# A change to a kernel

A Trainium2 kernel in raw Bass. Each change is traced through the code before it is run; then its result is given, and at the end why.

## The inputs

From the reference program:

~~~python
D_MODEL = 1024
BATCH = 1
SEQ = 256
DEPTH = 2
N_A = DEPTH // 2
N_B = DEPTH - N_A
H_A = 16
NOPE_A = 64
ROPE_A = 32
V_A = 64
Q_LORA = 768
KV_LORA = 256
WIDTH_A = H_A * V_A
QBLOCK = 128
H_B = 16
HD_B = 64
WIDTH_B = H_B * HD_B
MOBA_BLOCK = 256
MOBA_TOPK = 3
QCHUNK = 8
THETA = 10000.0
LN_EPS = 1e-5
RMS_EPS = 1e-6
ALPHA = (2 * DEPTH) ** 0.25
BETA = (8 * DEPTH) ** (-0.25)
DEPTH_2 = 1
EPS = 1e-6
GRID_W = 64
D_MIX = D_MODEL
GLA_HEADS = 4
GLA_DK = 64
GLA_DV = 128
GLA_KEY_WIDTH = GLA_HEADS * GLA_DK
GLA_WIDTH = GLA_HEADS * GLA_DV
GLA_GATE_RANK = 16
GLA_GATE_NORM = 16.0
GLA_CHUNK = 64
ATT_HEADS = 8
ATT_KV_HEADS = 2
ATT_HEAD_DIM = 64
ATT_WIDTH = ATT_HEADS * ATT_HEAD_DIM
ATT_KV_WIDTH = ATT_KV_HEADS * ATT_HEAD_DIM
Q_BLOCK = 128
ROPE_THETA = 10000.0
N_GROUPS = 8
EXPERTS_PER_GROUP = 8
N_EXPERTS = N_GROUPS * EXPERTS_PER_GROUP
TOP_K = 2
D_EXPERT = 512
MOE_BLOCK = 128
D_IN = 2336
_drawn_inputs = setup_inputs
def setup_inputs(seed=0):
    out = dict(first_inputs(seed))
    for name, value in second_inputs(seed + 1).items():
        if name != "x":
            out[name + "_2"] = value
    return out
def setup_inputs(seed=0):
    import zlib
    import numpy as np
    out = dict(_drawn_inputs(seed))
    spreads = {}
    factors = {'mla_q_norm': 8.0,
     'mla_kv_norm': 8.0,
     'gla_up_fwd_bias_2': 3.324,
     'gla_up_bwd_bias_2': 2.951,
     'gla_out_gain_2': 6.815,
     'q_norm_gain_2': 3.028,
     'k_norm_gain_2': 4.171,
     'att_out_gain_2': 3.177,
     'norm2_gain_2': 2.891,
     'b_group_2': 6.954,
     'b_expert_2': 8.0,
     'final_gain_2': 2.834}
    for name, (base, spread) in spreads.items():
        noise = np.random.default_rng([zlib.crc32(name.encode()), seed]).standard_normal(out[name].shape)
        drawn = base * np.exp(spread * noise) if base else spread * noise
        out[name] = __import__('jax').numpy.asarray(drawn.astype(out[name].dtype))
    for name, factor in factors.items():
        out[name] = (out[name] * factor).astype(out[name].dtype)
    return out
~~~

## The kernel

This version passes the check below. Parts that the changes do not touch are left out, as marked.

~~~python
from contextlib import ExitStack
import numpy as np
import concourse.bass as bass
from concourse import mybir
ALU = mybir.AluOpType
ACT = mybir.ActivationFunctionType
AX = mybir.AxisListType
F32 = mybir.dt.float32
F32R = mybir.dt.float32r
BF16 = mybir.dt.bfloat16
I32 = mybir.dt.int32
P = 128
D = 1024
SEQ = 256
TILES = SEQ // P
KD = D // P
# ... lines 17 to 34 left out
SLOTS = 32
GROUP = 4
ROUNDS = NE // GROUP
PASSES = SEQ // SLOTS
BIG = 1e30
RING = 6
FRONT = 4
FRONT_SLOT = (4, 0, 2, 3)
SLOT = 4096
LAG = 2
BLOCKS = (
# ... lines 46 to 69 left out
JOB = {job: n for n, job in enumerate(JOBS)}
def block_of(job):
    name, b, _ = job
    first = min(i for i, x in enumerate(BLOCKS) if x[0] == name)
    if (name, b) == ("moba_w_kv", 3):
        return first + 7
    return first if name == "mla_w_ukv" else first + b
LAST_JOB = [max(n for n, job in enumerate(JOBS) if block_of(job) == b) for b in range(len(BLOCKS))]
# ... lines 78 to 93 left out
for _n, (_name, _w) in enumerate((("mla", 4), ("ln0t0", 1), ("ln0t1", 1), ("ln1t0", 1), ("ln1t1", 1),
# ... lines 95 to 102 left out
def shape_constants():
# ... lines 104 to 121 left out
    src, dst = i[:, None], i[None, :]
# ... lines 123 to 125 left out
    out = {
# ... lines 127 to 136 left out
        "iota": np.tile(np.arange(1, SLOTS + 1), (P, 1)),
# ... lines 138 to 146 left out
def build(nc, t):
    where, const_cols = const_layout()
    with ExitStack() as ctx:
# ... lines 150 to 153 left out
        bank = [ctx.enter_context(nc.psum_tensor(f"bank{i}", [P, 512], F32)) for i in range(8)]
# ... lines 155 to 167 left out
        ring = sb("ring", [P, RING, SLOT])
        ring_lo = shared("ring_lo", [P, RING, SLOT], ring_at)
        consts = sb("consts", [P, const_cols])
        res = sb("res", [P, TILES, D])
# ... lines 172 to 174 left out
        expert_area = nc.alloc_sbuf_tensor_at("expert_area", [P, KD * SEQ], F32, offset=xt_at)
# ... lines 176 to 179 left out
        gate = within_spare("gate", [P, TILES, D], 0)
# ... lines 181 to 184 left out
        pair_probs_t = [within_spare(f"pair_probs_t{n}", [P, 512], at) for n, at in enumerate((3072, 3584, SLOT + 2752, SLOT + 3264))]
        latent_row = within_spare("latent_row", [P, D], 3072)
# ... lines 187 to 194 left out
        wide = sb("wide", [P, TILES, D])
        mixed_lo = shared("mixed_lo", [P, TILES, D], wide_at)
        val_at = aligned()
        val = sb("val", [P, TILES, D])
        stage_at = aligned()
        stage = sb("stage", [P, 4, 512])
        early_down = nc.alloc_sbuf_tensor_at("early_down", [P, SLOT], F32, offset=val_at)
# ... lines 202 to 208 left out
        values_hi = [shared(f"values_hi{n}", [P, SLOT // 2], at) for n, at in enumerate((qk_at, val_at))]
        stage_hi = [shared(f"stage_hi{n}", [P, SLOT // 2], at) for n, at in enumerate((qk_at + 4 * 6144, stage_at))]
        latents_hi = [shared(f"latents_hi{n}", [P, SLOT // 2], at) for n, at in enumerate((wide_at, spare_at + 8192))]
# ... lines 212 to 241 left out
        q_in = qk[:, 4608:5632].rearrange("p (d a s) -> p d a s", d=2, a=2)
        k_out = qk[:, 5632:6656].rearrange("p (t d n) -> p t d n", t=2, d=2)
        gla_t = qk[:, 6656:7680].rearrange("p (c s) -> p c s", c=4)
        z_t = qk[:, 7680:7936]
        gla_qk = stage[:, 0:2, :]
        decay = stage[:, 2:4, :]
        state = stage.rearrange("p n (a e) -> p n a e", a=2)
        state_b = val[:, :, 512:1024].rearrange("p t (a e) -> p t a e", a=2)
        att_q = gate[:, :, 512:1024]
        key_rows = wide[:, :, 0:320]
        k_padded = gate[:, :, 512:1024]
        group_probs_t = [probs_t.rearrange("p a b -> p (a b)"), tmp[:, 0, 0:512]]
        up_w = probs[0:33, 2:4, :].rearrange("p a b -> p (a b)")
        masked = wide[:, :, 512:1024]
        masked_back = tmp[:, :, 0:512]
        final_row = tmp[:, 1, :]
        extra = qk.rearrange("p (m n) -> p m n", m=2)
        picked = expert_area[:, 0:1024].rearrange("p (c s) -> p c s", c=KD)
        weighted = expert_area[:, 1280:1536].rearrange("p (t s) -> p t s", t=2)
        back = expert_area[:, 1536:1792]
        picked_pairs = expert_area[:, 0:1024].rearrange("p (c s) -> p c s", c=2 * KD)
# ... lines 263 to 273 stand in the diff
        top1, best1, top1_negative, top2, best2, ratio = (small[:, a:a + 2] for a in (168, 170, 172, 174, 176, 178))
        share, share1, share2 = (small[:, a:a + 2] for a in (180, 182, 184))
        logits = small[:, 0:2 * (NG + NE)].rearrange("p (t n) -> p t n", t=TILES)
        routing = tmp[:, 0, :].rearrange("p (t n) -> p t n", t=TILES)
        g_work, g_low = routing[:, :, 0:NG], routing[:, :, NG:2 * NG]
        work1, hot1, second, work2, chosen, part2 = (routing[:, :, a:a + NE] for a in (16, 80, 144, 208, 272, 336))
        q_scale = small[:, 192:194]
        logit_bank = bank[6:8]
        ranks_in = [bank[6][:, P:P + NE], bank[2][:, 0:NE]]
        counts_in = bank[3][:, 0:NE]
        routed = wide.rearrange("p t (c k) -> p t c k", c=KD)
        last_weighted = tmp[:, 0, 0:4 * P].rearrange("p (e t s) -> p e t s", e=2, t=TILES)
        last_back = tmp[:, 0, 4 * P:8 * P]
        first_stream = tmp[:, 1, :].rearrange("p (c s) -> p c s", c=KD)
        last_out = [weighted.rearrange("p t s -> p (t s)"), onehot.rearrange("p t s -> p (t s)")]
        final_sum = [[bank[4], bank[5]], [bank[6], bank[7]]]
        final_gain = early_down[0:1, 0:D]
        idle_bank = bank[1]
        hidden_in = bank[2][:, 0:2 * P]
        hidden_pair_in = [hidden_in, bank[0][:, 0:2 * P]]
        first_set = ring[:, 0:4, :].rearrange("p (m k) n -> p m (k n)", m=2)
        weight_sets = [first_set, second_set]
        back_in, down_in = bank[3][:, 0:2 * P], bank[3][:, 2 * P:4 * P]
# ... lines 297 to 378 left out
        gate_up_landed = [sem(f"gate_up_landed{i}") for i in range(2)]
        down_landed = [sem(f"down_landed{i}") for i in range(2)]
# ... lines 381 to 386 left out
        silu_done = sem("silu_done")
        hidden_ready = sem("hidden_ready")
        hidden_t_ready = sem("hidden_t_ready")
        down_in_psum = sem("down_in_psum")
# ... lines 391 to 463 left out
        def piece_of(b, piece):
            size = BLOCKS[b][1] // 2 * BLOCKS[b][3]
            k = 2 * SPLIT.index(b) + piece + 4
            if BLOCKS[b][0] == "mla_w_ukv":
                at = slice(1024 * piece, 1024 * piece + 1024)
                w, lo = (a[:, slot_of(b), :].rearrange("p (c n) -> p c n", c=2)[:, :, at] for a in (ring, ring_lo))
                return k, w, lo, hi_of(b, piece).rearrange("p (c n) -> p c n", c=2)
            at = slice(size * piece, size * (piece + 1))
            return k, ring[:, slot_of(b), at], ring_lo[:, slot_of(b), at], hi_of(b, piece)
        def quarter_of(i, b=0):
            at = slice(1024 * i, 1024 * i + 1024)
            return ring[:, slot_of(b), at], ring_lo[:, slot_of(b), at], ring_lo[:, (5, 1)[b], at]
# ... lines 476 to 492 left out
        def _(sp):
# ... lines 494 to 496 left out
            for i in range(4):
                if i < 3:
                    part = (slice(0, 256), slice(256, 512), slice(512, D))[i]
# ... lines 500 to 502 left out
            def load_small():
                for at, src in ((slice(0, Q_LORA), t["mla_q_norm"]), (slice(Q_LORA, D), t["mla_kv_norm"])):
# ... lines 505 to 528 left out
            for b, (name, kc, first, n) in enumerate(BLOCKS):
# ... lines 530 to 534 left out
                src = (w if name == "moba_w_kv" else w[0])[:, first:first + n].rearrange("(c p) n -> p c n", p=P)
                dst = ring[:, slot_of(b), 0:kc * n].rearrange("p (c n) -> p c n", c=kc)
                sp.dma_start(dst, src).then_inc(block_landed[b % FRONT], 16)
                if b == 13:
                    load_router()
                if b == 2:
                    load_small()
                    sp.dma_start(consts[:, P:], t["consts"][:, P:]).then_inc(consts_landed, 16)
            def gate_or_up(name, e, dst, signal):
                src = t[name][0, bass.ds(e, 1)].rearrange("e (p c) f -> p (e c f)", c=KD)
                sp.dma_start(dst, src).then_inc(signal, 16)
            def down(e, dst, signal):
                src = t["w_down_2"][0, bass.ds(e, 1)].rearrange("e (p k) n -> p (e k n)", k=4)
                sp.dma_start(dst, src).then_inc(signal, 16)
            def load_expert(e, parity, gate_up_free, down_free):
                gate_up_free()
                for k, name in enumerate(("w_gate_2", "w_up_2")):
                    gate_or_up(name, e, ring[:, 2 * parity + k, :], gate_up_landed[parity])
                down_free()
                down(e, ring[:, 4 + parity, :], down_landed[parity])
            def load_pair(e, q, frees):
                for name, k, free in (("w_gate_2", 0, frees[0]), ("w_up_2", 1, frees[1])):
# ... lines 557 to 565 stand in the diff
                return lambda: sp.wait_ge(hidden_in_psum, count)
            def down_taken(count):
                return lambda: sp.wait_ge(down_in_psum, count)
            def load_further_experts(first, rounds, before=0):
                with sp.Fori(0, rounds) as r:
                    for i in range(GROUP):
                        taken = before + first + GROUP * r + (GROUP - 1 + i)
                        load_expert(GROUP * r + (first + GROUP + i), i % 2, hidden_taken(taken), down_taken(taken))
            def load_further_pairs(first, rounds):
                with sp.Fori(0, rounds) as r:
# ... lines 576 to 583 stand in the diff
                hidden_taken(e - 1)()
                for half in range(2):
                    at = slice(4 * half, 4 * half + 4)
                    for k, name in enumerate(("w_gate_2", "w_up_2")):
                        src = t[name][0, e].rearrange("(p c) f -> p c f", c=KD)
                        sp.dma_start(gate_up[:, k, at], src[:, at]).then_inc(last_gate_up_landed[half], 16)
                down_taken(e - 1)()
                src = t["w_down_2"][0, e].rearrange("(p k) n -> p (k n)", k=4)
                for n, ks in enumerate(LAST_DOWN):
                    at = slice(D * ks[0], D * (ks[-1] + 1))
                    sp.dma_start(ring[:, 5, at], src[:, at]).then_inc(last_down_landed[n], 16)
            def load_late_down(n):
                if n == 0:
                    sp.wait_ge(logits_in_psum, 1)
                if n % 2:
                    sp.wait_ge(res_kept, n + 1)
                    sp.wait_ge(routed_ready, n // 2 + 1)
                if n == 2:
                    sp.wait_ge(gates_ready, 1)
                src = t["w_down_2"][0, 3].rearrange("(p k) n -> p k n", k=4)
                sp.dma_start(late_down[n], src[:, n, :]).then_inc(first_down_landed[3], 16)
            def load_first_experts():
                projected("w_in_2", 3)
                gate_or_up("w_gate_2", 0, ring[:, 0, :], first_gate_up_landed[0])
                projected("w_in_2", 4)
                down(0, ring[:, 2, :], first_down_landed[0])
                sp.wait_ge(decay_in_psum, 2)
                sp.wait_ge(gqa_ready, 2)
                gate_or_up("w_up_2", 3, spare[:, 1, :], first_gate_up_landed[3])
                sp.wait_ge(gla_intra, 2)
                down(2, early_down[:], first_down_landed[2])
                gate_or_up("w_up_2", 1, extra[:, 1, :], first_gate_up_landed[1])
                sp.wait_ge(scores_in_psum, UNIT0["g"] + UNITS_G)
                gate_or_up("w_gate_2", 1, extra[:, 0, :], first_gate_up_landed[1])
                sp.wait_ge(gla_gated, 2)
                sp.wait_ge(out_in_psum, OUT0["g"] + TILES)
                gate_or_up("w_gate_2", 3, spare[:, 0, :], first_gate_up_landed[3])
                projected("w_out_2", 0)
                down(1, ring[:, 5, :], first_down_landed[1])
                gate_or_up("w_gate_2", 2, ring[:, 3, :], first_gate_up_landed[2])
                load_late_down(0)
                projected("w_out_2", 1)
                gate_or_up("w_up_2", 0, ring[:, 1, :], first_gate_up_landed[0])
                gate_or_up("w_up_2", 2, ring[:, 4, :], first_gate_up_landed[2])
# ... lines 628 to 630 left out
            for part in range(4):
                if part < 3:
                    sp.wait_ge(first_part_used, part + 1)
                else:
                    hidden_taken(1)()
                at = slice(1024 * part, 1024 * part + 1024)
                for k, name in enumerate(("w_gate_2", "w_up_2")):
                    sp.dma_start(ring[:, k, at], t[name][0, 4].rearrange("(p c) f -> p (c f)", c=KD)[:, at]).then_inc(
                        second_gate_up_landed[0], 16)
                if part == 2:
                    load_late_down(2)
            down_taken(1)()
            down(5, ring[:, 2, :], second_down_landed[1])
            hidden_taken(2)()
            for k, name in enumerate(("w_gate_2", "w_up_2")):
                gate_or_up(name, 6, extra[:, k, :], second_gate_up_landed[2])
            down_taken(2)()
            down(4, ring[:, 5, :], second_down_landed[0])
            hidden_taken(3)()
            for k, name in enumerate(("w_gate_2", "w_up_2")):
                gate_or_up(name, 5, ring[:, 3 + k, :], second_gate_up_landed[1])
            down_taken(3)()
            down(6, early_down[:], second_down_landed[2])
            hidden_taken(4)()
            for k, name in enumerate(("w_gate_2", "w_up_2")):
                gate_or_up(name, 7, spare[:, k, :], second_gate_up_landed[3])
            down_taken(5)()
            down(7, ring[:, 5, :], second_down_landed[3])
# ... lines 659 to 670 stand in the diff
            most = sp.value_load(largest[0:1, 0:1], min_val=0, max_val=SEQ)
            with sp.If(most > SLOTS):
                with sp.Fori(1, PASSES) as p:
                    for e in range(GROUP):
                        load_expert(e, e % 2, hidden_taken(NE * p + (e - 1)), down_taken(NE * p + (e - 1)))
                    load_further_experts(0, ROUNDS - 1, NE * p)
            for n, (tile, at) in enumerate(((0, 0), (0, 512), (1, 512))):
                half = slice(at, at + 512)
                sp.wait_ge(out_ready, n + 1)
                sp.dma_start(t["out"][0, tile * P:(tile + 1) * P, half], wide[:, tile, half]).then_inc(out_stored, 16)
            sp.wait_ge(out_stored, 16 * 4)
        @block.gpsimd
        def _(pool):
            def scale_gla_heads(r, n):
                pool.wait_ge(rsqrt_done, n + 1)
                for tile in range(TILES):
                    o = wide[:, tile, 0:512]
                    o3 = o.rearrange("p (h d) -> p h d", h=4)
                    nc.gpsimd.tensor_tensor(o3, o3, r[:, 4 * tile:4 * tile + 4].rearrange(
                        "p (h a) -> p h a", a=1).to_broadcast([P, 4, GDV]), ALU.mult).then_inc(gla_normed, 1)
# ... lines 691 to 707 left out
            def queries_in():
# ... lines 709 to 711 left out
                for n, (tile, way) in enumerate([(i, j) for i in range(TILES) for j in range(2)]):
# ... lines 713 to 733 left out
        def _(act):
# ... lines 735 to 774 left out
            def split_hi(b, piece, chunks=range(4)):
                k, w, _, hi = piece_of(b, piece)
                if piece == 0 and chunks[0] == 0:
# ... lines 778 to 783 left out
                else:
                    n, first_gain = BLOCKS[b][3], WEIGHT_GAIN[BLOCKS[b][0]] + 4 * piece
                    for c in chunks:
                        gain = gain_cols[:, first_gain + c:first_gain + c + 1]
                        last = nc.scalar.mul(hi[:, n * c:n * c + n], w[:, n * c:n * c + n], gain)
                if chunks[-1] == 3:
# ... lines 790 to 840 left out
            for n, job in enumerate([("mla_w_uq", b, tile) for b in range(4) for tile in range(TILES)]):
# ... lines 842 to 852 left out
            for n, job in enumerate([("mla_w_ukv", b, tile) for b in range(4) for tile in range(TILES)]):
# ... lines 854 to 882 left out
            def softmax_pairs(kind):
                for p in range(PAIRS):
                    if kind == "b" and 12 <= p < 14:
                        for chunks in (range(2), range(2, 4)):
                            split_hi(block_of(("w_in_2", 0, 0)), p - 12, chunks)
# ... lines 888 to 947 left out
            for n, (b, tile) in enumerate([(b, tile) for b in range(2) for tile in range(TILES)]):
# ... lines 949 to 973 left out
            for k, (w, b) in enumerate((("gla_up_fwd_2", "gla_up_fwd_bias_2"), ("gla_up_bwd_2", "gla_up_bwd_bias_2"))):
# ... lines 975 to 1045 left out
            for tile in range(TILES):
                act.wait_ge(proj_in_sbuf, JOB["w_out_2", 1, tile] + 1)
                squares(res[:, tile, :], 186 + tile, unused).then_inc(sumsq_done, 1)
# ... lines 1049 to 1059 left out
            def silu_gate(n, i, of=0):
                act.wait_ge(hidden_in_psum, GROUP * n + (i + 1))
                nc.scalar.activation(act_g_pair[of], hidden_pair_in[of][:, 0:P], ACT.Silu).then_inc(silu_done, 1)
            def drain_down(n, i):
                act.wait_ge(down_in_psum, GROUP * n + (i + 1))
                nc.scalar.copy(expert_out[SLOTS * i:SLOTS * i + SLOTS, 0:256], down_in[0:32, :])
                nc.scalar.copy(expert_out[SLOTS * i:SLOTS * i + SLOTS, 256:512],
                               down_in[32:64, :]).then_inc(down_drained_act, 1)
# ... lines 1068 to 1073 left out
            with act.Fori(2, ROUNDS - 1) as r:
                for q in range(2):
                    for parity in range(2):
                        silu_gate(r, 2 * q + parity, parity)
                    for parity in range(2):
                        drain_down(r, 2 * q + parity)
# ... lines 1080 to 1082 left out
            for i in range(GROUP):
# ... lines 1084 to 1086 left out
                else:
                    act.wait_ge(down_in_psum, NE - GROUP + i + 1)
                    nc.scalar.copy(last_out[i - 2][0:64, :], down_in[0:64, :]).then_inc(down_drained_act, 1)
            with act.If(most > SLOTS):
# ... lines 1091 to 1093 left out
            for tile in range(TILES):
# ... lines 1095 to 1097 left out
                for half in range(2):
                    k = 2 * tile + half
                    last = nc.scalar.activation(expert_area[:, 512 * k:512 * k + 512], final_sum[tile][half][:],
# ... lines 1101 to 1108 left out
        def _(dve):
# ... lines 1110 to 1146 left out
            def split_lo(b, pieces=(0, 1), chunks=range(4)):
                for piece in pieces:
# ... lines 1149 to 1151 left out
                    if BLOCKS[b][0] not in WEIGHT_GAIN:
                        if len(chunks) < 4:
                            at = slice(n * chunks[0], n * (chunks[-1] + 1))
                            w, lo, hi = w[:, at], lo[:, at], hi[:, at]
                        last = nc.vector.tensor_tensor(lo, w, hi.bitcast(F32), ALU.subtract)
                    else:
                        first_gain = WEIGHT_GAIN[BLOCKS[b][0]] + 4 * piece
                        for c in chunks:
# ... lines 1160 to 1163 left out
                    if chunks[-1] == 3:
                        last.then_inc(split_ready, 1)
            def mix_lo(tile):
                for half in range(2):
                    n = tr[0]
                    dve.wait_ge(x_hi_drained, 16 + 2 * tile + half + 1)
                    chunks = slice(4 * half, 4 * half + 4)
                    dst = mixed_lo[:, tile, 512 * half:512 * half + 512].rearrange("p (c s) -> p c s", s=P)
                    nc.vector.tensor_tensor(dst, tr_bank[n % 2][:].rearrange("p (c s) -> p c s", s=P),
                                            xt_hi[:, chunks, tile * P:tile * P + P].bitcast(F32),
# ... lines 1174 to 1218 left out
            for tile in range(TILES):
                if tile == 0:
                    dve.wait_ge(latent_row_landed, 32)
                for n, at in enumerate((slice(0, Q_LORA), slice(Q_LORA, D))):
# ... lines 1223 to 1342 left out
            def attention_pairs(kind, beside=(), first=0):
                for step in range(PAIRS + 2):
                    if first <= step < PAIRS:
# ... lines 1346 to 1385 left out
            attention_pairs("a", first=2)
            def ask_norm1(tile):
                rs, column = f"norm1t{tile}", 18 + tile
                dve.wait_ge(sumsq_done, 2 + tile + 1)
                ask(rs, nc.vector.tensor_scalar(variances(rs), small[:, column:column + 1], 1 / D, RMS_EPS,
# ... lines 1391 to 1414 left out
            def output_side(layer, name, first, second):
# ... lines 1416 to 1420 left out
                first()
# ... lines 1422 to 1533 left out
            for tile in range(TILES):
                at = slice(HD * tile, HD * tile + HD)
                for x, heads, first, k in ((att_q[:, tile, :], QH, 0, 0), (att_kv[:, tile, 0:128], KVH, QH, 2)):
                    x3 = x.rearrange("p (h d) -> p h d", h=heads)
                    link(nc.vector.tensor_tensor(x3, x3, r[:, 10 * tile + first:10 * tile + first + heads].rearrange(
# ... lines 1539 to 1545 left out
            for n, (tile, way) in enumerate([(i, j) for i in range(TILES) for j in range(2)]):
# ... lines 1547 to 1614 left out
            def first_out_lo(*chunks):
                return lambda: split_lo(first_out, (1,), chunks)
# ... lines 1617 to 1635 left out
            def ask_norm2(tile):
                dve.wait_ge(sumsq_done, 4 + tile + 1)
                ask(f"norm2t{tile}", nc.vector.tensor_scalar(variances(f"norm2t{tile}"), small[:, 186 + tile:187 + tile],
                                                             1 / D, RMS_EPS, ALU.mult, ALU.add))
# ... lines 1640 to 1676 left out
            def onehot_of(r, tile):
                nc.vector.tensor_tensor(
                    onehot[:, tile, :].rearrange("p (e s) -> p e s", e=GROUP),
                    const("iota").rearrange("p (e s) -> p e s", e=1).to_broadcast([P, GROUP, SLOTS]),
                    rank[:, tile, bass.ds(GROUP * r, GROUP)].rearrange("p (e s) -> p e s", s=1).to_broadcast(
                        [P, GROUP, SLOTS]), ALU.is_equal).then_inc(onehot_ready, 1)
# ... lines 1683 to 1698 left out
            onehot_of(0, 1)
            def onehots(r):
                for tile in range(TILES):
                    onehot_of(r, tile)
            def weights(r, n):
                dve.wait_ge(onehot_ready, 3 * n + 2)
                for tile in range(TILES):
                    last = nc.vector.tensor_tensor(
                        weighted[:, tile, :].rearrange("p (e s) -> p e s", e=GROUP),
                        onehot[:, tile, :].rearrange("p (e s) -> p e s", e=GROUP),
                        gates[:, tile, bass.ds(GROUP * r, GROUP)].rearrange("p (e s) -> p e s", s=1).to_broadcast(
                            [P, GROUP, SLOTS]), ALU.mult)
                last.then_inc(onehot_ready, 1)
            def take_picked(n):
                for half in range(2):
                    dve.wait_ge(picked_in_psum, 2 * n + (half + 1))
                    gains = pick_gain[:, 4 * half:4 * half + 4].rearrange("p (c a) -> p c a", a=1)
                    nc.vector.tensor_tensor(picked[:, 4 * half:4 * half + 4, :],
                                            bank[half][:].rearrange("p (c s) -> p c s", c=4),
                                            gains.to_broadcast([P, 4, P]), ALU.mult).then_inc(picked_ready, 1)
# ... lines 1719 to 1732 stand in the diff
                nc.vector.tensor_copy(expert_out[SLOTS * i:SLOTS * i + SLOTS, 768:1024],
                                      down_in[96:128, :]).then_inc(down_drained_dve, 1)
            def expert_round(r, n, following=True, taken=False):
                if not taken:
                    weights(r, n)
                    take_picked(n)
                if following:
                    dve.wait_ge(onehot_ready, 3 * n + 3)
                    onehots(r + 1)
                take_back(n)
                for i in range(GROUP):
                    hidden_of(GROUP * n + i)
                    drain_down(n, i)
            def take_picked_pairs(n):
                for half in range(2):
                    dve.wait_ge(picked_in_psum, 2 * n + (half + 1))
                    gains = pair_gain[:, 8 * half:8 * half + 8].rearrange("p (c a) -> p c a", a=1)
                    nc.vector.tensor_tensor(picked_pairs[:, 8 * half:8 * half + 8, :],
                                            bank[half][:].rearrange("p (c s) -> p c s", c=8),
                                            gains.to_broadcast([P, 8, 64]), ALU.mult).then_inc(picked_ready, 1)
            def paired_round(r):
                weights(r, r)
                take_picked_pairs(r)
                dve.wait_ge(onehot_ready, 3 * r + 3)
                onehots(r + 1)
# ... lines 1758 to 1764 stand in the diff
                weights(n, n)
                dve.wait_ge(onehot_ready, 3 * n + 3)
                for e in range(2):
                    slots = slice(P - SLOTS * (2 - e), P - SLOTS * (1 - e))
                    for tile in range(TILES):
                        last = nc.vector.tensor_copy(
                            last_weighted[:, e, tile, :].rearrange("p (j s) -> p j s", j=4),
                            weighted[:, tile, slots].rearrange("p (j s) -> p j s", j=1).to_broadcast([P, 4, SLOTS]))
                last.then_inc(last_weighted_ready, 1)
                take_picked(n)
                take_back(n)
                for i in range(GROUP):
                    hidden_of(GROUP * n + i)
                    if i == 0:
                        dve.wait_ge(last_back_in_psum, 1)
                        nc.vector.tensor_copy(last_back, bank[0][:]).then_inc(last_back_ready, 1)
                    if i < 2:
                        drain_down(n, i)
                        dve.wait_ge(row_in_psum, i + 1)
                        nc.vector.tensor_copy(final_row[:, 512 * i:512 * i + 512], idle_bank[:]).then_inc(row_ready, 1)
                    else:
                        dve.wait_ge(down_in_psum, GROUP * n + i + 1)
                        nc.vector.tensor_copy(last_out[i - 2][64:P, :], down_in[64:P, :]).then_inc(down_drained_dve, 1)
            take_picked(0)
            dve.wait_ge(total_in_psum, 1)
            link(nc.vector.tensor_reduce(small[:, 190:191], counts_in, AX.X, ALU.max))
            nc.vector.tensor_copy(largest[:], small[:, 190:191]).then_inc(routing_ready, 1)
            dve.wait_ge(gates_exp, 2)
            link(nc.vector.scalar_tensor_tensor(share, ratio, 1.0, g_sum, ALU.add, ALU.mult))
            link(nc.vector.reciprocal(share1, share))
            link(nc.vector.tensor_tensor(share2, share1, ratio, ALU.mult))
            for tile in range(TILES):
                at = slice(tile, tile + 1)
                last = nc.vector.tensor_scalar(part2[:, tile, :], work2[:, tile, :], best2[:, at], share2[:, at],
                                               ALU.is_equal, ALU.mult)
            link(last)
            for tile in range(TILES):
                last = nc.vector.scalar_tensor_tensor(gates[:, tile, :], hot1[:, tile, :], share1[:, tile:tile + 1],
                                                      part2[:, tile, :], ALU.mult, ALU.add)
            last.then_inc(gates_ready, 1)
            dve.wait_ge(gates_ready, 1)
# ... lines 1806 to 1811 stand in the diff
            most = dve.value_load(largest[0:1, 0:1], min_val=0, max_val=SEQ)
            last_round(ROUNDS - 1)
            with dve.If(most > SLOTS):
                dve.wait_ge(final_in_psum, TILES)
                with dve.Fori(1, PASSES) as p:
                    dve.wait_ge(onehot_ready, 3 * ROUNDS * p)
                    nc.vector.tensor_scalar(rank[:], rank[:], -float(SLOTS), None, ALU.add).then_inc(rank_moved, 1)
                    dve.wait_ge(rank_moved, p)
                    onehots(0)
                    with dve.Fori(0, ROUNDS - 1) as r:
                        expert_round(r, ROUNDS * p + r)
                    expert_round(ROUNDS - 1, ROUNDS * p + (ROUNDS - 1), False)
                dve.wait_ge(sum_in_psum, ALL_SUMS)
            def ask_final(tile):
                dve.wait_ge(final_squared, tile + 1)
                a = 144 + 2 * tile
                link(nc.vector.tensor_tensor(small[:, 148 + tile:149 + tile], small[:, a:a + 1], small[:, a + 1:a + 2],
                                             ALU.add))
                ask(f"finalt{tile}", nc.vector.tensor_scalar(variances(f"finalt{tile}"), small[:, 148 + tile:149 + tile],
                                                             1 / D, RMS_EPS, ALU.mult, ALU.add))
            dve.wait_ge(row_ready, 2)
# ... lines 1833 to 1850 left out
        def _(pe):
            tr = [0]
            def transposes(blocks):
# ... lines 1854 to 1856 left out
                for i, x in enumerate(blocks):
# ... lines 1858 to 1863 left out
            def project_piece(job, piece, chunks=range(4)):
# ... lines 1865 to 1875 left out
                if piece == 0 and chunks[0] == 0:
                    pe.wait_ge(proj_in_sbuf, n - 1)
                for c in chunks[:per]:
# ... lines 1879 to 1883 left out
                    for n, (x, w) in enumerate(((x_hi[at], hi), (x_hi[at], lo), (whole_lo, hi))):
                        last = nc.tensor.matmul(dst, x, w[:, c, :], start=(piece == 0 and c == 0 and n == 0),
                                                stop=(piece == 1 and c == per - 1 and n == 2))
                if piece == 1 and chunks[-1] == 3:
# ... lines 1888 to 1928 left out
            def attention_pairs(kind, score, values, beside, first=0):
# ... lines 1930 to 1944 left out
                for step in range(PAIRS + 3):
                    if first <= step < PAIRS:
# ... lines 1947 to 2131 left out
            for i, n in enumerate((0, 2, 1, 3)):
# ... lines 2133 to 2231 left out
            for tile in range(TILES):
                for h in range(GH):
                    pair, odd = h // 2, h % 2
                    rows = slice(GDK * odd, GDK * odd + GDK)
                    for j in range(2):
                        chunk = 2 * tile + j
                        ways = [(0, chunk - 1)] * (chunk > 0) + [(1, NCHUNK - 2 - chunk)] * (chunk < NCHUNK - 1)
                        for k, (way, step) in enumerate(ways):
# ... lines 2240 to 2262 left out
            def router(tile, chunks):
                xt_ready()
                turned = xt[:, :, 0:P] if tile else first_stream
                for c in chunks:
                    last = nc.tensor.matmul(logit_bank[tile][:, 0:NG + NE], turned[:, c, :], router_w[:, c, :],
# ... lines 2268 to 2332 left out
                        last = nc.tensor.matmul(bank[c // 4][:, P * (c % 4):P * (c % 4) + P],
                                                routed[:, tile, c, :], onehot[:, tile, :], start=(tile == 0),
                                                stop=(tile == TILES - 1))
                    if c % 4 == 3:
                        last.then_inc(picked_in_psum, 1)
            def turn_weights(n):
                pe.wait_ge(onehot_ready, 3 * n + 3)
                for tile in range(TILES):
                    last = nc.tensor.transpose(back_in[:, P * tile:P * tile + P], weighted[:, tile, :], ident)
                last.then_inc(back_in_psum, 1)
            def gate_and_up(i, gate_up, chunks, released=False):
                both = gate_up.rearrange("p m (c j q) -> p m c j q", c=KD, j=4)
                for c in chunks:
                    for j in range(4):
                        last = nc.tensor.matmul(hidden_in[SLOTS * j:SLOTS * j + SLOTS, :],
                                                picked[:, c, SLOTS * i:SLOTS * i + SLOTS],
                                                both[:, :, c, j, :], start=(c == 0), stop=(c == KD - 1))
                    if c == KD - 1:
                        last.then_inc(hidden_in_psum, 1)
                    elif released and c % 2:
# ... lines 2353 to 2367 stand in the diff
            def gate_up_of(n, i):
                if n == 0:
                    return (ring[:, 0:2, :], extra, ring[:, 3:5, :], spare)[i]
                if n == 1 and i >= 2:
                    return (extra, spare)[i - 2]
                if n == 1:
                    return ring[:, 3 * (i % 2):3 * (i % 2) + 2, :]
                return ring[:, 2 * (i % 2):2 * (i % 2) + 2, :]
            def down_of(n, i):
                if n == 0:
                    return (ring[:, 2, :], ring[:, 5, :], early_down, late_down)[i]
                if n == 1:
                    return (ring[:, 5, :], ring[:, 2, :], early_down, ring[:, 5, :])[i]
                return ring[:, 4 + i % 2, :]
            def expert(n, i, fixed=None, unsignalled=0):
                x = GROUP * n + i
                gate_up, down_w = gate_up_of(fixed, i), down_of(fixed, i)
                if fixed == 0:
                    pe.wait_ge(first_gate_up_landed[i], 32)
                elif fixed == 1:
                    pe.wait_ge(second_gate_up_landed[i], 32 if i else 128)
                else:
                    pe.wait_ge(gate_up_landed[i % 2], 64 * (n - (ROUNDS - 1)) + (32 * (ROUNDS - 3) + 32 * (i // 2) + 32
                                                                           - 32 * unsignalled * (i % 2)))
                if i == 0:
                    for half in range(2):
                        pe.wait_ge(picked_ready, 2 * n + half + 1)
                        gate_and_up(i, gate_up, range(4 * half, 4 * half + 4), fixed == 0)
                    turn_weights(n)
                else:
                    gate_and_up(i, gate_up, range(KD))
# ... lines 2399 to 2403 left out
                else:
                    pe.wait_ge(down_landed[i % 2], 32 * (n - 2) + (16 * (i // 2) + 16 - 16 * unsignalled * (i % 2)))
                if i:
                    down_drained(x)
                down(down_w, range(4))
# ... lines 2409 to 2416 left out
            def pick_pairs(n):
# ... lines 2418 to 2420 left out
                for c in range(2 * KD):
                    for tile in range(TILES):
                        for parity in range(2):
                            last = nc.tensor.matmul(
                                bank[c // 8][64 * parity:64 * parity + 64, 64 * (c % 8):64 * (c % 8) + 64],
                                rows[:, tile, c % 8, :, c // 8], slots[:, tile, :, parity, :], start=(tile == 0),
# ... lines 2427 to 2429 left out
            def pair_gate_up(q):
                both = weight_sets[q].rearrange("p m (c j n) -> p m c j n", c=2 * KD, j=4)
                for c in range(2 * KD):
                    for parity in range(2):
                        rows = slice(64 * parity, 64 * parity + 64)
                        for j in range(4):
                            last = nc.tensor.matmul(hidden_pair_in[parity][SLOTS * j:SLOTS * j + SLOTS, :],
                                                    picked_pairs[rows, c, SLOTS * q:SLOTS * q + SLOTS],
                                                    both[rows, :, c, j, :], start=(c == 0), stop=(c == 2 * KD - 1))
                        if c == 2 * KD - 1:
                            last.then_inc(hidden_in_psum, 1)
            def paired_round(n):
                pick_pairs(n)
                for q in range(2):
                    pe.wait_ge(gate_up_landed[q], 32 * (n - 2) + 32)
                    if q == 0:
                        pe.wait_ge(picked_ready, 2 * n + 2)
                    nc.tensor.matmul(bank[2][0:SLOTS, 4 * P - SLOTS:4 * P], ident[:, 0:SLOTS], ident[:, 0:SLOTS],
                                     start=True, stop=True)
                    pair_gate_up(q)
                    if q == 0:
                        turn_weights(n)
# ... lines 2452 to 2461 stand in the diff
                    pick_first(1)
                else:
                    pick_tokens(n)
                for i in range(GROUP):
                    expert(n, i, fixed, unsignalled)
                sum_round(n)
            def spread_row(half):
                nc.tensor.matmul(idle_bank[:], const("ones")[0:1, :], final_gain[:, 512 * half:512 * half + 512],
                                 start=True, stop=True).then_inc(row_in_psum, 1)
            def stay_awake(n):
                pairs = consts[:, 0:2 * P].bitcast(BF16)
                for _ in range(n):
                    nc.tensor.matmul(idle_bank[:], pairs[:, 0:P], pairs, start=True, stop=True)
            def last_round(n):
                pick_tokens(n)
                expert(n, 0)
                pe.wait_ge(last_weighted_ready, 1)
                for e in range(2):
                    for tile in range(TILES):
                        k = TILES * e + tile
# ... lines 2482 to 2488 left out
                rows = slice(0, SLOTS * 2)
# ... lines 2490 to 2497 left out
                def packed_sums(e):
                    pe.wait_ge(last_back_ready, 1)
                    down_drained(GROUP * n + e + 3)
                    for turn in range(2):
                        pe.wait_ge(final_begun, 2 * e + turn + 1)
                        for tile, j in ((0, turn), (0, 2 + turn), (1, 1 - turn), (1, 3 - turn)):
                            rows = slice(SLOTS * j, SLOTS * j + SLOTS)
# ... lines 2505 to 2515 left out
                for half in range(2):
                    pe.wait_ge(last_gate_up_landed[half], 32)
                    gate_and_up(i, ring[:, 2:4, :], range(4 * half, 4 * half + 4))
# ... lines 2519 to 2521 left out
                for landed_down, ks in zip(last_down_landed, LAST_DOWN):
                    pe.wait_ge(landed_down, 16)
                    down(ring[:, 5, :], ks)
# ... lines 2525 to 2532 left out
            with pe.If(most > SLOTS):
# ... lines 2534 to 2548 left out
~~~

## The check

Each version is built for the chip and then run in the instruction-level simulator with its race detector on. The run must end, and the outputs must be finite and agree with the reference within bounds. A version can fail by a data race, a semaphore race, a deadlock, NaN or inf, wrong values, a read of memory that it has not written, or a refusal by the build. The simulator fills memory that was never written with NaN and refuses most reads of bytes that still belong to an earlier tile. The race detector takes semaphore waits and drains, with what follows from them, as order. Queue order serves between TensorE's matmuls and transposes, except in the row-tile case below; on another engine it does not order a compute instruction's write after an earlier compute instruction's read, whatever the distance. It also counts as data races, when nothing orders them, two engines on one PSUM bank and 32-partition quadrant, reads included; two matmuls from different row tiles of one tiling mode into one bank and quadrant; and two Pool instructions in which different Q7 cores both read or both write the same 16 partitions, the cores being counted from each operand's start partition. A wait on an engine's compute instruction covers its earlier compute instructions. Most reads of SBUF or PSUM bytes last written under another tensor's name are refused, padding included.

## Change 1, to the kernel above

~~~diff
--- before.py
+++ after.py
@@ -263,11 +263,12 @@
         act_g = expert_area[:, 1792:1920]
         hidden = expert_area[:, 1920:2048]
         act_g_pair = [act_g, expert_area[:, 1024:1152]]
-        hidden_pair = [hidden, expert_area[:, 1152:1280]]
+        hidden_zeros = early_down[:, 2048:2560].rearrange("p (w n) -> p w n", w=2)
+        hidden_pair_t = early_down[:, 2560:3072].rearrange("p (w n) -> p w n", w=2)
+        down_pair = ring[:, 4:6, :].rearrange("p k n -> p (k n)")
         unused = consts[:, where["cum_fwd"][0]:where["iota"][0]]
         expert_out = unused[:, 0:1024]
         hidden_t = unused[:, 1024:1152]
-        hidden_t_pair = [hidden_t, unused[:, 1408:1536]]
         onehot = unused[:, 1152:1408].rearrange("p (t s) -> p t s", t=2)
         g_exp = small[:, 200:216].rearrange("p (t n) -> p t n", t=TILES)
         g_top, g_best, g_negative, g_sum = (small[:, a:a + 2] for a in (160, 162, 164, 166))
@@ -557,9 +558,10 @@
                     free()
                     src = t[name][0, bass.ds(e, 2)].rearrange("e (p c) f -> (e p) (c f)", c=2 * KD)
                     sp.dma_start(weight_sets[q][:, k, :], src).then_inc(gate_up_landed[q], 16)
+                frees[2]()
                 for parity in range(2):
-                    frees[2 + parity]()
-                    down(e + parity, ring[:, 4 + parity, :], down_landed[parity])
+                    src = t["w_down_2"][0, bass.ds(e + parity, 1)].rearrange("e (f k) n -> f (e k n)", k=2 * 4)
+                    sp.dma_start(down_pair[parity::2, :], src).then_inc(down_landed[parity], 16)
             def projected(name, b):
                 sp.wait_ge(proj_in_psum, JOB[name, b, TILES - 1] + 1)
             def hidden_taken(count):
@@ -576,8 +578,7 @@
                     for q in range(2):
                         e = GROUP * r + (first + 2 * q)
                         used = hidden_taken(GROUP * r + (first + 2 * q - 2))
-                        load_pair(e, q, (used, used, down_taken(GROUP * r + (first + 2 * q - 1)),
-                                         down_taken(GROUP * r + (first + 2 * q))))
+                        load_pair(e, q, (used, used, down_taken(e)))
             def load_last_expert():
                 e = NE - 1
                 gate_up = ring[:, 2:4, :].rearrange("p m (c f) -> p m c f", c=KD)
@@ -659,12 +660,19 @@
             def fifth_used():
                 hidden_taken(6)()
                 down_taken(6)()
-            load_pair(8, 0, (hidden_taken(5), fifth_used, hidden_taken(6), down_taken(8)))
-            load_pair(10, 1, (hidden_taken(8), hidden_taken(7), down_taken(9), down_taken(10)))
+            load_pair(8, 0, (hidden_taken(5), fifth_used, down_taken(8)))
+            load_pair(10, 1, (hidden_taken(8), hidden_taken(7), down_taken(10)))
             load_further_pairs(3 * GROUP, ROUNDS - 4)
             e = NE - GROUP
-            load_expert(e, 0, hidden_taken(e - 2), down_taken(e - 1))
-            load_expert(e + 1, 1, hidden_taken(e - 2), down_taken(e))
+            hidden_taken(e - 2)()
+            for i in range(2):
+                if i:
+                    hidden_taken(e)()
+                for k, name in enumerate(("w_gate_2", "w_up_2")):
+                    gate_or_up(name, e + i, ring[:, 2 * i + k, :], gate_up_landed[i])
+            down_taken(e)()
+            for i in range(2):
+                down(e + i, ring[:, 4 + i, :], down_landed[i])
             load_expert(e + 2, 0, hidden_taken(e + 1), down_taken(e + 1))
             load_last_expert()
             sp.wait_ge(routing_ready, 1)
@@ -1719,14 +1727,21 @@
             def take_back(n):
                 dve.wait_ge(back_in_psum, n + 1)
                 nc.vector.tensor_copy(back, back_in).then_inc(back_ready, 1)
-            def hidden_of(x, of=0):
+            def hidden_of_pair(x, of):
                 dve.wait_ge(silu_done, x + 1)
-                gate_up = [a.rearrange("p (q k) -> p k q", k=4)
+                gate_up = [a.rearrange("p (q k) -> p k q", k=8)
                            for a in (act_g_pair[of], hidden_pair_in[of][:, P:2 * P])]
-                nc.vector.tensor_tensor(hidden_pair[of].rearrange("p (k q) -> p k q", k=4), *gate_up,
-                                        ALU.mult).then_inc(hidden_ready, 1)
+                own = hidden_zeros[:, of, :].rearrange("p (k q e) -> p k q e", k=8, e=2)[:, :, :, of]
+                nc.vector.tensor_tensor(own, *gate_up, ALU.mult).then_inc(hidden_ready, 1)
                 dve.wait_ge(hidden_ready, x + 1)
-                nc.vector.transpose(hidden_t_pair[of], hidden_pair[of]).then_inc(hidden_t_ready, 1)
+                nc.vector.transpose(hidden_pair_t[:, of, :], hidden_zeros[:, of, :]).then_inc(hidden_t_ready, 1)
+            def hidden_of(x):
+                dve.wait_ge(silu_done, x + 1)
+                gate_up = [a.rearrange("p (q k) -> p k q", k=4) for a in (act_g, hidden_in[:, P:2 * P])]
+                nc.vector.tensor_tensor(hidden.rearrange("p (k q) -> p k q", k=4), *gate_up, ALU.mult).then_inc(
+                    hidden_ready, 1)
+                dve.wait_ge(hidden_ready, x + 1)
+                nc.vector.transpose(hidden_t, hidden).then_inc(hidden_t_ready, 1)
             def drain_down(n, i):
                 dve.wait_ge(down_in_psum, GROUP * n + i + 1)
                 nc.vector.tensor_copy(expert_out[SLOTS * i:SLOTS * i + SLOTS, 512:768], down_in[64:96, :])
@@ -1758,7 +1773,7 @@
                 take_back(r)
                 for q in range(2):
                     for parity in range(2):
-                        hidden_of(GROUP * r + (2 * q + parity), parity)
+                        hidden_of_pair(GROUP * r + (2 * q + parity), parity)
                     for parity in range(2):
                         drain_down(r, 2 * q + parity)
             def last_round(n):
@@ -1806,6 +1821,7 @@
             weights(0, 0)
             expert_round(0, 0, taken=True)
             expert_round(1, 1)
+            nc.vector.memset(hidden_zeros, 0.0)
             with dve.Fori(2, ROUNDS - 1) as r:
                 paired_round(r)
             dve.wait_ge(routing_ready, 1)
@@ -2353,15 +2369,23 @@
                         last.then_inc(first_part_used, 1)
             def hidden_turned(x):
                 pe.wait_ge(hidden_t_ready, x + 1)
-            def down(down_w, chunks, turned=hidden_t):
+            def down(down_w, chunks):
                 w = down_w if isinstance(down_w, list) else [down_w[:, D * k:D * k + D] for k in range(4)]
                 for k in chunks:
                     for j in range(4):
                         last = nc.tensor.matmul(down_in[SLOTS * j:SLOTS * j + SLOTS, :],
-                                                turned[:, SLOTS * k:SLOTS * k + SLOTS],
+                                                hidden_t[:, SLOTS * k:SLOTS * k + SLOTS],
                                                 w[k][:, 256 * j:256 * j + 256], start=(k == 0), stop=(k == 3))
                 if k == 3:
                     last.then_inc(down_in_psum, 1)
+            def down_of_pair(parity):
+                for k in range(8):
+                    for j in range(4):
+                        last = nc.tensor.matmul(down_in[SLOTS * j:SLOTS * j + SLOTS, :],
+                                                hidden_pair_t[:, parity, SLOTS * k:SLOTS * k + SLOTS],
+                                                down_pair[:, D * k + 256 * j:D * k + 256 * j + 256],
+                                                start=(k == 0), stop=(k == 7))
+                last.then_inc(down_in_psum, 1)
             def down_drained(x):
                 pe.wait_ge(down_drained_act, x)
                 pe.wait_ge(down_drained_dve, x)
@@ -2452,10 +2476,12 @@
                     for parity in range(2):
                         i = 2 * q + parity
                         hidden_turned(GROUP * n + i)
-                        pe.wait_ge(down_landed[parity], 32 * (n - 2) + (16 * q + 16))
+                        if parity == 0:
+                            for landed in down_landed:
+                                pe.wait_ge(landed, 32 * (n - 2) + (16 * q + 16))
                         if i:
                             down_drained(GROUP * n + i)
-                        down(ring[:, 4 + parity, :], range(4), hidden_t_pair[parity])
+                        down_of_pair(parity)
                 sum_round(n)
             def expert_round(n, fixed=None, unsignalled=0):
                 if fixed == 0:
~~~

### Trace

1. Hunks in order.
- Names: `hidden_pair` and `hidden_t_pair` go. `hidden_zeros` (early_down 2048:2560), `hidden_pair_t` (2560:3072) and `down_pair` (ring slots 4 and 5 flattened, 8192 wide) come.
- `load_pair`: one free, then two down DMAs to alternate partitions, on `down_landed[parity]`.
- `load_further_pairs`: the down free is `down_taken(e)`.
- Loads of 8 and 10, then of experts 60 and 61, are re-gated.
- DVE: `hidden_of_pair` and a plain `hidden_of`; the paired round calls the former; a memset precedes the loop.
- PE: `down` is fixed to `hidden_t`; `down_of_pair` has 8 k-steps; both `down_landed` are awaited at parity 0.

2. Shapes of the DMA. `"e (f k) n -> f (e k n)"` with k=8 over 512 rows gives f=64 and 8·1024=8192 columns. `down_pair[parity::2, :]` is 64 partitions by 8192. The shapes match. Partition 2f+parity, column 1024k+n holds row 8f+k of expert e+parity. The step of two partitions lies in dim 0 of a DMA operand. The Trainium skill's page on SBUF restricts dim 0 to one row for compute engines only, and its DMA page takes the partition from dim 0. Each row is a 32 KiB run.

3. Does the hidden layout agree? Gate/up output sits at partition 32j+s, column c, for f-index 128j+c. `"p (q k) -> p k q", k=8` makes c=8q+k with q in 0..15, so the f-index is 8(16j+q)+k. `own` puts it in column 32k+2q+of. Blockwise transposition moves it to partition 32j+2q+of, column 32k+s. The contraction partition is then 2(16j+q)+of, and `down_pair` there holds row 8(16j+q)+k of expert `of`. With k=7, j=3, q=15, of=1: partition 127, row 511. They agree. The other parity's partitions hold zeros, and they multiply the other expert's finite weights.

4. Are those zeros present, and never NaN? The memset covers all 512 columns under the name `early_down`, and `own` for `of` writes only columns of that parity in its own w half. The zero columns survive every round. `hidden_pair_t` is fully written by each [128,256] transpose, both dimensions multiples of 32. Zero times garbage could give NaN if one expert's weights had not landed, but the parity 0 loop waits for both semaphores before the first matmul.

5. Memset against earlier users of early_down. Expert 6 reads it on PE; `drain_down(1, 2)` waits `down_in_psum` ≥ 7 and `drain_down(1, 3)` waits 8, both ahead of the memset. Its load landed before PE read it. `final_gain` takes columns 0:1024, disjoint from 2048:3072. Its load is in left-out lines.

6. Memset against the later DVE write and read: it carries no increment. After round 1, `onehot_ready` is 8. `weights(2, 2)` waits 8, which does not cover the memset, then raises it to 9. `dve.wait_ge(onehot_ready, 3 * r + 3)` waits 9, met only by that last multiply, which is issued after the memset. A wait on an engine's compute instruction covers its earlier compute instructions, so the memset is ordered before `own` is written.

7. Reuse inside the loop. For q=1, `own` rewrites hidden_zeros that the q=0 transpose read. Between them `drain_down` waits for `down_in_psum` 4r+1 and 4r+2. PE raised those after `hidden_turned`, so the transposes are finished. The same waits show that PE has finished reading `hidden_pair_t`. Parity 1 uses a separate half, so parity 0's transpose does not meet it. The same holds from q=1 to the next round. Within one expert, `hidden_ready` x+1 orders multiply before transpose.

8. Freeing slots 4 and 5. Every pair now fills both, so both experts of the previous pair must be finished: `down_taken(e)` requires e completions, experts 0..e-1. For e=8 that is all of rounds 0 and 1, including expert 5's `up` in slot 4 and expert 7's `down` in slot 5. PE order covers the gate/up reads. For e=10 it covers 8 and 9. In the loop, the first trip has e=12 and 14, a middle one (r=6) 36 and 38, the last (r=11) 56 and 58. All are sound.

9. Could the later free close a cycle? Load 8's gate and up are issued before `down_taken(8)`. Experts 0..7 depend only on earlier loads. Load 10's gate/up stands behind the downs of 8 and 9, but PE's q=0 half waits only for `gate_up_landed[0]` and these downs. It completes 8 and 9, which releases `down_taken(10)`. No cycle.

10. Semaphore values. In round 2, q=0, PE waits 16 on both, then 32 for q=1; each load adds 16 per parity. The next addition follows `down_taken`, after PE has passed both waits. Round 14, q=1 waits 32·12+32=416, and 13 rounds give 416.

11. Tail, e=60. `hidden_taken(58)` frees ring 0:4, last read by pair 56, 57. Could the increment for expert 61 on `gate_up_landed[1]` meet PE's wait for pair 58? `hidden_taken(60)` puts it after that pair's matmuls, so no. Values: 416+32=448 is what `expert(15, i)` waits for i=0 and 1, and 480 for i=2. `down_taken(60)` ends all paired reads of slots 4 and 5; 416+16=432 matches the wait 32·13+16. The load of expert 62 then waits for expert 60. Gate/up 60 and 61 need nothing from the last round, so no cycle here either.

12. PSUM and operands. `down_of_pair` writes quadrant j of bank 3, starting at k=0 and stopping at k=7. That is one open group per quadrant, with all 128 rows, so there are no mixed row tiles. For i≥1 `down_drained` precedes. For i=0 the guards around `turn_weights` and `sum_round` are partly left out, and their place is unchanged. The multiply has one PSUM and one SBUF input and an SBUF output starting at partition 0. All is legal.

13. The two down DMAs of a pair are unordered, but partitions 0, 2, … and 1, 3, … never share a byte. Only a detector that took bounding boxes would object, and the check speaks of the same memory.

14. Remaining names: `last_round` and `expert_round` call `hidden_of(x)` with one argument, and `down` keeps its two. The further passes use `hidden` and `hidden_t` only.

15. Weighing: no fault was found. The riskiest access is the transpose reading memset zeros, closed by `dve.wait_ge(onehot_ready, 3 * r + 3)`; next is the shared fill of slots 4 and 5, closed by `down_taken(e)`. Remaining doubt lies in the stepped partition slice and in unseen users of early_down 2048:3072. The forecast is a pass.

Verdict before the run: it passes the check (chance of passing: 83 in 100).

### Result

The version passed the check.

## Why change 1 passed

A near version failed with a semaphore race:

~~~text
SemaphoreRace: PE (I-6154) waits for semaphore $202 gate_up_landed1 >= 416, which can be met by SP (I-279) (incremented it to 400), SP (I-281) (incremented it to 416) and also by SP (I-296) (incremented it to 432), SP (I-297) (incremented it to 448): on hardware the wait may pass after either.
~~~

From that version to this one:

~~~diff
--- before.py
+++ after.py
@@ -667,4 +667,6 @@
             hidden_taken(e - 2)()
             for i in range(2):
+                if i:
+                    hidden_taken(e)()
                 for k, name in enumerate(("w_gate_2", "w_up_2")):
                     gate_or_up(name, e + i, ring[:, 2 * i + k, :], gate_up_landed[i])
~~~

The tightest place is the tail load of expert 61. In round 14 PE waits `gate_up_landed[1]` at 32·12+32 = 416 for pair 58, 59, and SP's next two DMAs on that semaphore raise it to 432 and 448. These are gate and up of expert 61.

`hidden_taken(e - 2)()`, a count of 58, only shows that pair 56, 57 has left ring slots 0 to 3. It says nothing about PE having passed the wait for 416. The line `hidden_taken(e)()` under `if i:` waits for `hidden_in_psum` 60, whose last increments follow the matmuls of pair 58, 59, and those follow the wait. So both further increments come after it.

The near version lacks exactly those two lines. Its message names PE's wait `>= 416`, met by SP's 400 and 416 and also by 432 and 448. The last three are the counts just derived, and 400 is the first of the two increments for pair 58, 59.

Before the change, `load_expert(e, 0, hidden_taken(e - 2), down_taken(e - 1))` ran first. Its `down_taken(59)` needs expert 58's down product, which PE issues after `pair_gate_up(1)`; this held expert 61's loads back. The change moved gate and up of expert 61 ahead of the tail's first down wait, and the `down_taken(58)` before them counts only experts 0 to 57, so the new line must do that work. The rule comes from the message: a wait must not be one that later increments, ordered neither after it nor after the increments it counts, can also meet. The DMA page warns likewise about DMAs in flight that share one semaphore.

The trace in hindsight. The forecast was right. Step 11 decided it: it asked whether expert 61's increment on `gate_up_landed[1]` could meet PE's wait for pair 58, and closed it with `hidden_taken(60)`. Recounted, 416, 448 and 480 hold, as do 9 for `onehot_ready` in round 2 and `down_taken(8)` and `down_taken(10)` for the first pairs. Step 15 ranked the memset and the slots 4 and 5 as riskier and did not list this wait. Steps 5 and 12 leaned on left-out lines about `final_gain` and about `turn_weights` and `sum_round`. The pass settles for the simulator the doubts over the stepped slice `down_pair[parity::2, :]` and unseen users of `early_down`; for the chip neither was run.

To carry over. When loads are regrouped so that a DMA is issued before a buffer-freeing wait that used to precede it, check that its increment is still ordered after every earlier wait on the same semaphore, or after the increments which that wait counts, even where its destination bytes are already free.
